# A change to a kernel

A Trainium2 kernel in raw Bass. Each change is traced through the code before it is run; then its result is given, and at the end why.

## The inputs

From the reference program:

~~~python
D_MODEL = 1024
BATCH = 1
SEQ = 1024
DEPTH = 2
CHUNK = 64
Q_BLOCK = 128
HEAD_DIM = 64
EPS = 1e-5
NEG = -1e30
A_HEADS = 4
A_V_DIM = 2 * HEAD_DIM
B_HEADS = 4
B_KV_HEADS = 2
B_GROUP = B_HEADS // B_KV_HEADS
B_WINDOW = 128
B_WIN_CHUNKS = B_WINDOW // CHUNK
C_HEADS = 4
N_ALIBI = A_HEADS + B_HEADS
D_MIX = A_HEADS * A_V_DIM + B_HEADS * HEAD_DIM + C_HEADS * HEAD_DIM
D_FF = 4 * D_MODEL
SPLIT_SIZES = (
    A_HEADS * 2 * HEAD_DIM,
    A_HEADS * 2 * HEAD_DIM,
    A_HEADS * A_V_DIM,
    B_HEADS * HEAD_DIM,
    B_KV_HEADS * HEAD_DIM,
    B_KV_HEADS * HEAD_DIM,
    C_HEADS * HEAD_DIM,
    C_HEADS * HEAD_DIM,
    C_HEADS * HEAD_DIM,
    C_HEADS,
)
D_IN = sum(SPLIT_SIZES)
kernel_name = "hybrid_diff_swa_sink_fox_block"
_drawn_inputs = setup_inputs
def setup_inputs(seed: int = 0) -> dict:
    key = jax.random.key(seed)
    ks = jax.random.split(key, 13)
    nrm = jax.random.normal
    f32 = jnp.float32
    x = nrm(ks[0], (BATCH, SEQ, D_MODEL), f32)
    w_in = nrm(ks[1], (DEPTH, D_MODEL, D_IN), f32) * D_MODEL ** -0.5
    a_lambda = 0.1 * nrm(ks[2], (DEPTH, 4, HEAD_DIM), f32)
    a_subln = 1.0 + 0.02 * nrm(ks[3], (DEPTH, A_V_DIM), f32)
    b_sinks = 0.5 * nrm(ks[4], (DEPTH, B_HEADS), f32)
    c_fbias = 3.0 + 0.5 * nrm(ks[5], (DEPTH, C_HEADS), f32)
    w_out = nrm(ks[6], (DEPTH, D_MIX, D_MODEL), f32) * D_MIX ** -0.5
    g_mix = 1.0 + 0.02 * nrm(ks[7], (DEPTH, D_MODEL), f32)
    g_mlp = 1.0 + 0.02 * nrm(ks[8], (DEPTH, D_MODEL), f32)
    w_up = nrm(ks[9], (DEPTH, D_MODEL, D_FF), f32) * D_MODEL ** -0.5
    w_down = nrm(ks[10], (DEPTH, D_FF, D_MODEL), f32) * D_FF ** -0.5
    g_final = 1.0 + 0.02 * nrm(ks[11], (D_MODEL,), f32)
    return {"x": x, "w_in": w_in, "a_lambda": a_lambda, "a_subln": a_subln, "b_sinks": b_sinks,
            "c_fbias": c_fbias, "w_out": w_out, "g_mix": g_mix, "g_mlp": g_mlp,
            "w_up": w_up, "w_down": w_down, "g_final": g_final}
def setup_inputs(seed=0):
    import zlib
    import numpy as np
    out = dict(_drawn_inputs(seed))
    spreads = {}
    factors = {'a_subln': 4.618, 'b_sinks': 37.517, 'g_final': 23.147, 'c_fbias': 22.976, 'g_mlp': 4.792}
    for name, (base, spread) in spreads.items():
        noise = np.random.default_rng([zlib.crc32(name.encode()), seed]).standard_normal(out[name].shape)
        drawn = base * np.exp(spread * noise) if base else spread * noise
        out[name] = __import__('jax').numpy.asarray(drawn.astype(out[name].dtype))
    for name, factor in factors.items():
        out[name] = (out[name] * factor).astype(out[name].dtype)
    return out
~~~

## The kernel

This version passes the check below. Parts that the changes do not touch are left out, as marked.

~~~python
import math
from contextlib import ExitStack
import numpy as np
import concourse.bass as bass
from concourse import mybir
F32 = mybir.dt.float32
F32R = mybir.dt.float32r
ALU = mybir.AluOpType
ACT = mybir.ActivationFunctionType
AX = mybir.AxisListType
P = 128
BANK = 512
KB = 1024
class Half:
    def __init__(self, index, step, units, slab=None, side=0):
        self.index, self.step, self.units, self.slab, self.side = index, step, units, slab, side
        self.blocks = sum(n for _, _, n in units)
        self.last = False
        self.used = None
        self.frees = 0
class Slot:
    def __init__(self, step, first, half):
        self.step, self.first, self.half = step, first, half
        self.values = None
# ... lines 25 to 30 stand in the diff
def hybrid_encoder(nc, x, w_in, a_lambda, a_subln, b_sinks, c_fbias, w_out, g_mix, g_mlp,
                   w_up, w_down, g_final, out):
    _, S, D = x.shape
    DEPTH = w_in.shape[0]
    HD = a_lambda.shape[2]
# ... lines 36 to 40 left out
    NC = D // P
    NQ = S // P
# ... lines 43 to 46 left out
    OFF_BQ = OFF_AV + AH * 2 * HD
# ... lines 48 to 56 left out
    ORDER = [("B", 0), ("B", 1), ("C", 0), ("C", 1), ("A", 0), ("A", 1), ("A", 2), ("A", 3)]
    PAIRS = len(ORDER)
    FIRST_A = 4
# ... lines 60 to 63 left out
    Q, K, V_ = 0, 1, 2
    SLABS = [None, (0, Q), (0, K), (0, V_), (1, Q), (2, K), (2, Q), (2, V_)]
# ... lines 66 to 70 left out
    LATE = 6
# ... lines 72 to 84 left out
    def kv_slot(p):
        return 0 if ORDER[p][0] == "B" else (p + 1) % 2
# ... lines 87 to 89 left out
    def window(t):
        p, i = t // NQ, t % NQ
        blocks = min(i + 1, 2) if ORDER[p][0] == "B" else i + 1
# ... lines 93 to 100 left out
    MIX_AT = {53: [0, 1], 54: [2, 3], 55: [4, 5], 61: [6]}
    SCALE_AT = {FIRST_A * NQ + 2 * NQ + 3: (0, 2), FIRST_A * NQ + 3 * NQ + 2: (2, 3)}
    halves, slots = [], []
    def add_half(step, units, slab=None, side=0):
        halves.append(Half(len(halves), step, units, slab, side))
        return halves[-1]
    for t in range(NT + 1):
        mine = []
        if t:
            grp, b = ORDER[(t - 1) // NQ][0], window(t - 1)[1]
            if grp == "A":
                mine = [add_half(t - 1, [(0, at, min(4, b - at))]) for at in range(0, b, 4)]
            elif 2 * b <= 4:
                mine = [add_half(t - 1, [(0, 0, b), (1, 0, b)])]
# ... lines 115 to 122 stand in the diff
    NHALF = len(halves)
    assert NHALF % 2 == 0
    mix_ready = {}
    used = 0
    for h in halves:
        if h.slab is None:
            h.used = used
            used += 1
# ... lines 131 to 134 left out
    NUSED = used
# ... lines 136 to 138 left out
    for t in range(NT):
# ... lines 140 to 142 left out
        for k, (n, s) in enumerate(now):
            if s.turns_v is not None:
                continue
            for _ in range(held - total + -(-total * (k + 1) // len(now))):
                if not todo or (todo[0][0] == OUT and n < mix_slot[todo[0][1]] + 2):
                    break
                s.pieces.append(todo.pop(0))
                held -= 1
                if not todo or todo[0][0] != s.pieces[-1][0]:
                    s.ends = s.pieces[-1][0]
                    if s.ends < IN and SLABS[s.ends][1] == V_:
# ... lines 154 to 159 stand in the diff
    for n, s in enumerate(slots):
# ... lines 161 to 167 stand in the diff
            slots[n + 2 if n2 == EXTRA + 1 else n].split.append(n2)
            if last.ends + 2 == EXTRA - 1:
                extra = slots[n + 3]
        last = s
    extra.split.append(EXTRA)
    for n, s in enumerate(slots):
        if s.ends is not None and s.ends < IN:
            p, kind = SLABS[s.ends]
# ... lines 176 to 181 left out
    for t in range(NT):
        now = [s for s in slots if s.step == t and (s.half is None or s.half.slab is None)]
        wide = phases(t) == 2
        for j in range(2):
            at = (j + 2 if len(now) >= 4 else j) if wide else 0
# ... lines 187 to 191 left out
    x_rows = x[0].rearrange("(b p) d -> p b d", p=P)
# ... lines 193 to 195 left out
    with ExitStack() as ctx:
        def sem(name):
            return ctx.enter_context(nc.semaphore(name))
        base = (nc.sbuf_base + 31) // 32 * 32
        def place(name, shape, offset, dtype=F32):
            return nc.alloc_sbuf_tensor_at(name, shape, dtype, offset=base + offset)
        W_AT, REGION_AT, PT_AT = 0, (20 * KB, 84 * KB), 148 * KB
        TMP_AT, RMS_AT, GATE_AT, X_AT, T_AT = 156 * KB, 160 * KB, 164 * KB, 168 * KB, 200 * KB
        w_raw = place("w_raw", [P, NC, P], W_AT)
        w_hi = place("w_hi", [P, 2, NC, P], W_AT + 4 * KB, F32R)
        w_lo = place("w_lo", [P, 2, NC, P], W_AT + 12 * KB, F32R)
        wide_hi = [place(f"wide_hi{r}", [P, NC, S], REGION_AT[r], F32R) for r in range(2)]
        wide_lo = [place(f"wide_lo{r}", [P, NC, S], REGION_AT[r] + 32 * KB, F32R) for r in range(2)]
        q_his = [place(f"q_hi{r}", [P, 2, S], REGION_AT[r], F32R) for r in range(2)]
        q_los = [place(f"q_lo{r}", [P, 2, S], REGION_AT[r] + 8 * KB, F32R) for r in range(2)]
        k_his = [place(f"k_hi{r}", [P, 2, S], REGION_AT[r] + 16 * KB, F32R) for r in range(2)]
        k_los = [place(f"k_lo{r}", [P, 2, S], REGION_AT[r] + 24 * KB, F32R) for r in range(2)]
        v_partss = [place(f"v_parts{r}", [P, 2, NQ, 2, P], REGION_AT[r] + 32 * KB, F32R) for r in range(2)]
        probss = [place(f"probs{r}", [P, 4, S], REGION_AT[r] + 48 * KB) for r in range(2)]
        first_rows = place("first_rows", [P, NQ, D], REGION_AT[1])
        first_sq = place("first_sq", [P, NQ, S], REGION_AT[1] + 32 * KB)
        rows = place("rows", [P, NQ, D], REGION_AT[0])
# ... lines 218 to 223 stand in the diff
        lam_raw = place("lam_raw", [P, DEPTH * 4 * HD], PT_AT + 4 * KB)
        lam_prod_place = place("lam_prod", [P, DEPTH * 2 * HD], PT_AT + 6 * KB)
        sq_sum = place("sq_sum", [P, S], TMP_AT)
        part = place("part", [P, S], TMP_AT)
# ... lines 228 to 233 stand in the diff
        cursor = [T_AT]
        def small(name, shape, dtype=F32):
            t = place(name, shape, cursor[0], dtype)
# ... lines 237 to 239 left out
        ident_raw = place("ident_raw", [P, P], PT_AT + 7 * KB)
        ident_r = small("ident_r", [P, P], F32R)
        ident = ident_r[:].bitcast(F32)
# ... lines 243 to 271 left out
        par_raw = place("par_raw", [64, P], TMP_AT)
        ps = [ctx.enter_context(nc.psum_tensor(f"ps{i}", [P, 2 * BANK], F32)) for i in range(4)]
        w_loaded = sem("w_loaded")
        w_hi_done = sem("w_hi_done")
        w_split = sem("w_split")
# ... lines 277 to 283 stand in the diff
        sq_added = sem("sq_added")
        h_hi_done = sem("h_hi_done")
        h_split = sem("h_split")
# ... lines 287 to 294 left out
        part_hi = sem("part_hi")
# ... lines 296 to 307 left out
        combined = sem("combined")
        inv_ready = sem("inv_ready")
        turned = sem("turned")
# ... lines 311 to 316 stand in the diff
        o_var = sem("o_var")
        o_rms = sem("o_rms")
        o_inv_done = sem("o_inv_done")
# ... lines 320 to 322 left out
        setup_pool = sem("setup_pool")
        setup_dve = sem("setup_dve")
        setup_act = sem("setup_act")
        setup_pe = sem("setup_pe")
        par_loaded = sem("par_loaded")
# ... lines 328 to 334 left out
        def bank_of(l, half):
            return (NHALF * l + half.index) % 2
        def at_slab(half):
# ... lines 338 to 346 stand in the diff
                for g in (g_mix, g_mlp):
                    sp.dma_start(par_raw[r:r + NC, :], g[l].rearrange("(c p) -> c p", p=P)).then_inc(par_loaded, 16)
                    r += NC
            sp.dma_start(par_raw[r:r + NC, :], g_final.rearrange("(c p) -> c p", p=P)).then_inc(par_loaded, 16)
            sp.dma_start(par_raw[NPAR:NPAR + DEPTH, :], a_subln).then_inc(par_loaded, 16)
            sp.dma_start(par_raw[NPAR + DEPTH:NPAR + 2 * DEPTH, F_ROW:P], c_fbias).then_inc(par_loaded, 16)
            def load(l, n, parts):
                if LOADS * l or not isinstance(n, int) or n:
                    sp.wait_ge(w_split, LOADS * l + n)
                for dst, src in parts:
                    sp.dma_start(dst, src).then_inc(w_loaded, 16)
# ... lines 358 to 360 left out
            for l in range(DEPTH):
                win = w_dram(w_in, l)
                def load_proj(s):
                    if s == 0:
                        return load(l, s, halves_of(win[:, :, D_IN - P:D_IN]))
                    p, kind = SLABS[s]
                    grp, n = ORDER[p]
                    if grp == "B" and kind == Q:
                        at = OFF_BQ + HD * n
                        return load(l, s, [(w_raw[:, :, g * HD:(g + 1) * HD],
                                            win[:, :, at + 2 * HD * g:at + 2 * HD * g + HD]) for g in range(2)])
                    c0 = {"A": (0, OFF_AK, OFF_AV), "B": (OFF_BQ, OFF_BK, OFF_BV), "C": (OFF_CQ, OFF_CK, OFF_CV)}[grp][kind]
                    c0 += 0 if grp == "B" else P * n
# ... lines 374 to 381 stand in the diff
                    load_proj(s)
                    if s == 4:
                        sp.wait_ge(cum_ready, l + 1)
                        sp.dma_start(cum_saved[l].rearrange("(h s) -> h s", h=CH), cum[P - CH:P]).then_inc(cum_stored, 16)
# ... lines 386 to 388 left out
                def restore(c):
                    sp.wait_ge(turned, NHALF * l + mix_ready[c])
                    sp.dma_start(xt[:, c], x_saved[:, c]).then_inc(x_back[c], 16)
# ... lines 392 to 414 left out
            for i in range(4):
                w = D // 4
                sp.wait_ge(rows_done, 2 * (i + 1))
                sp.dma_start(out_rows[:, :, i * w:(i + 1) * w], rows[:, :, i * w:(i + 1) * w]).then_inc(out_done, 16)
            sp.wait_ge(out_done, 4 * 16)
        @block.gpsimd
        def _(pool):
            pool.memset(par_raw[:], 0.0).then_inc(setup_pool, 1)
            pool.memset(ident_raw[:], 0.0).then_inc(setup_pool, 1)
            pool.memset(causal_raw[:], 0.0).then_inc(setup_pool, 1)
# ... lines 425 to 448 left out
            for l in range(DEPTH):
# ... lines 450 to 472 left out
                nc.gpsimd.tensor_tensor(xw_lo[:].rearrange("p i k n -> p (i k) n"), w_raw[:, 0:2 * NPARTIAL],
                                        xw_hi[:].rearrange("p i k n -> p (i k) n").bitcast(F32),
                                        ALU.subtract).then_inc(w_split, 1)
# ... lines 476 to 480 left out
        def _(act):
            A = nc.scalar
            def split_load(l, n):
                act.wait_ge(w_loaded, 32 * LOADS * l + 32 * n + 32)
                if n == EXTRA:
                    A.activation(xw_hi[:].rearrange("p i k n -> p (i k) n"), w_raw[:, 0:2 * NPARTIAL],
                                 ACT.Copy).then_inc(w_hi_done, 1)
# ... lines 488 to 491 left out
                A.activation(w_hi[:, w_slot(l, d)], w_raw[:], ACT.Copy).then_inc(w_hi_done, 1)
# ... lines 493 to 501 left out
            def root_mean_square(n):
                act.wait_ge(ss_done, n + 1)
                A.activation(rms_col[:], ps[2][:, 0:NQ], ACT.Sqrt, bias=eps[:, 0:1], scale=1.0 / D).then_inc(rms_done, 1)
# ... lines 505 to 516 stand in the diff
                A.activation(wide_hi[0][:, c], xt[:, c], ACT.Copy, scale=param[:, c:c + 1]).then_inc(h_hi_done, 1)
                spill(c)
                if c in (0, 3):
                    split_load(0, c // 3)
                if c >= NC // 2:
                    for b in range(2):
                        first_squares(2 * (c - NC // 2) + b)
            act.drain()
            A.activation(rms_col[:], row_sq[:], ACT.Sqrt, bias=eps[:, 0:1], scale=1.0 / D).then_inc(rms_done, 1)
            for l in range(DEPTH):
                here, there = l % 2, (l + 1) % 2
                q_hi, k_hi, v_parts, probs = q_his[there], k_his[there], v_partss[there], probss[there]
                def part_high(s):
                    p, kind = SLABS[s]
                    if kind == V_:
                        act.wait_ge(v_turned, NTURNS * l + sum(1 for z in SLABS[1:s + 1] if z[1] == V_))
                        A.activation(v_parts[:, kv_slot(p), :, 0], ps[3 if s == 3 else 1][:].rearrange("p (b d) -> p b d", d=P),
                                     ACT.Copy).then_inc(part_hi, 1)
                        return
                    act.wait_ge(evacuated, EVACS * l + s + 1)
                    dst = q_hi[:, q_slot(p)] if kind == Q else k_hi[:, kv_slot(p)]
                    A.activation(dst, part[:], ACT.Copy).then_inc(part_hi, 1)
                if l:
# ... lines 540 to 562 left out
                def exponentials(t, j):
                    p, i = t // NQ, t % NQ
                    grp, n = ORDER[p]
                    width, at = window(t)[1] * P, (2 * t + j) % 8
# ... lines 567 to 575 left out
                def half_high(half):
                    act.wait_ge(turned, NHALF * l + half.index + 1)
                    bank = bank_of(l, half)
# ... lines 579 to 584 left out
                    if NUSED * l + half.frees:
                        act.wait_ge(pt_used, NUSED * l + half.frees)
                    A.activation(pt_hi[:, bank, 0:half.blocks], src.rearrange("p (b q) -> p b q", q=P),
                                 ACT.Copy).then_inc(pt_hi_done, 1)
                def finish_o(t):
                    p, i = t // NQ, t % NQ
                    grp, n = ORDER[p]
                    act.wait_ge(o_summed, NT * l + t + 1)
                    if grp == "A":
                        if NQ * (AH * l + n) + i:
                            act.wait_ge(o_squared, NQ * (AH * l + n) + i)
                        A.activation(o_junk[:], o_out[:, p, i * P:(i + 1) * P], ACT.Square,
                                     accum_out=o_sq[:, n * NQ + i:n * NQ + i + 1]).then_inc(o_squared, 1)
                        return
                    act.wait_ge(inv_ready, NQ * FIRST_A * l + t + 1)
                    for j in range(2):
                        at = i * P + (HD * n if grp == "B" else HD * j)
                        o = o_out[:, j if grp == "B" else p, at:at + HD]
                        e = A.activation(o, o, ACT.Copy, scale=inv_sum[:, (2 * t + j) % 8:(2 * t + j) % 8 + 1])
                    e.then_inc(o_normed, 1)
                def rms_of_heads(n0, n1):
                    act.wait_ge(o_var, 3 * l + (1 if n0 == 0 else n0))
                    A.activation(o_inv[:, n0 * NQ:n1 * NQ], o_inv[:, n0 * NQ:n1 * NQ], ACT.Sqrt).then_inc(o_rms, 1)
# ... lines 608 to 620 stand in the diff
                        split_load(l, n)
                    if s.step in SCALE_AT and s.first:
                        rms_of_heads(*SCALE_AT[s.step])
                if slots[-1].summed is not None:
                    finish_o(slots[-1].summed)
                finish_o(NT - 1)
# ... lines 627 to 638 left out
                def next_weights(k, j):
                    act.wait_ge(w_loaded, 32 * (LOADS * l + FFN_LOAD + 2) + 32 * k + 32)
                    act.wait_ge(slab_done, DONE * l + FFN_DONE + 1 + k)
                    A.activation(w_hi[:, w_slot(l, FFN_DONE + j)], w_raw[:], ACT.Copy).then_inc(w_hi_done, 1)
                def hidden(g, m, j):
# ... lines 644 to 646 left out
                    A.activation(u_hi[:, 2 * m + j], ring[j][:], ACT.Copy).then_inc(relu_sq, 1)
# ... lines 648 to 683 left out
        def _(dve):
# ... lines 685 to 701 left out
            dve.wait_ge(setup_pe, 1)
            V.tensor_copy(param[:], ps[1][:, 0:64])
            dve.wait_ge(setup_pool, 7)
# ... lines 705 to 707 left out
            def split_load(l, n):
                dve.wait_ge(w_hi_done, LOADS * l + n + 1)
                j = w_slot(l, load_done(n))
                V.tensor_tensor(w_lo[:, j], w_raw[:], w_hi[:, j].bitcast(F32), ALU.subtract).then_inc(w_split, 1)
            def h_low(count, hi, lo, c, gain):
                dve.wait_ge(h_hi_done, count)
                V.scalar_tensor_tensor(out=lo[:, c], in0=xt[:, c], scalar=param[:, gain:gain + 1],
                                       in1=hi[:, c].bitcast(F32), op0=ALU.mult, op1=ALU.subtract).then_inc(h_split, 1)
# ... lines 716 to 718 left out
            for c in range(NC):
                dve.wait_ge(x_turned, c + 1)
                V.tensor_copy(xt[:, c], ps[2 + c % 2][:]).then_inc(x_ready, 1)
# ... lines 722 to 727 left out
            dve.wait_ge(setup_pool, 8)
            lam_prod = lam_prod_place[:].rearrange("p (a d) -> p a d", d=HD)
            V.tensor_reduce(lam_dot[:], lam_prod, AX.X, ALU.add).then_inc(setup_dve, 1)
            for n in range(DEPTH):
                for p in range(2):
                    for j in range(2):
                        at = 4 * n + 2 * p + j
# ... lines 735 to 737 left out
            for n in range(DEPTH):
                lam_init = 0.8 - 0.6 * math.exp(-0.3 * n)
                for c in range(AH):
                    V.tensor_scalar(mix_gain[:, n * NC + c:n * NC + c + 1], param[:, NPAR + n:NPAR + n + 1],
                                    1.0 - lam_init, None, ALU.mult)
            V.drain()
            for l in range(DEPTH):
                here, there = l % 2, (l + 1) % 2
                q_hi, q_lo, k_hi, k_lo = q_his[there], q_los[there], k_his[there], k_los[there]
                v_parts, probs = v_partss[there], probss[there]
                def evacuate(s):
                    dve.wait_ge(slab_done, DONE * l + s + 1)
                    if s > 1:
                        dve.wait_ge(split_done, NSPLIT * l + s - 1)
                    p, kind = SLABS[s]
                    src = ps[s % 2 if s < 4 else 1]
                    if kind == Q:
                        e = V.scalar_tensor_tensor(out=part[:], in0=src[:], scalar=q_scale[:, p:p + 1], in1=inv_rms[:],
                                                   op0=ALU.mult, op1=ALU.mult)
                    else:
                        e = V.tensor_tensor(part[:], src[:], inv_rms[:], ALU.mult)
                    e.then_inc(evacuated, 1)
                def part_low(s):
                    p, kind = SLABS[s]
                    dve.wait_ge(part_hi, NSPLIT * l + s)
                    if kind == V_:
                        e = V.tensor_tensor(v_parts[:, kv_slot(p), :, 1], ps[3 if s == 3 else 1][:].rearrange("p (b d) -> p b d", d=P),
                                            v_parts[:, kv_slot(p), :, 0].bitcast(F32), ALU.subtract)
                    elif kind == Q:
                        e = V.tensor_tensor(q_lo[:, q_slot(p)], part[:], q_hi[:, q_slot(p)].bitcast(F32), ALU.subtract)
                    else:
                        e = V.tensor_tensor(k_lo[:, kv_slot(p)], part[:], k_hi[:, kv_slot(p)].bitcast(F32), ALU.subtract)
# ... lines 770 to 773 left out
                V.tensor_tensor(cum[96:P], ps[0][96:P], inv_rms[96:P], ALU.mult).then_inc(evacuated, 1)
# ... lines 775 to 797 left out
                def biased_max(t, ph):
                    p, i = t // NQ, t % NQ
                    grp, n = ORDER[p]
                    k0, blocks = window(t)
# ... lines 802 to 828 left out
                    if grp == "B":
                        for j in range(2):
                            at = 4 * l + 2 * p + j
# ... lines 832 to 836 left out
                def combine(t):
# ... lines 838 to 846 left out
                    V.scalar_tensor_tensor(out=probs[:, (2 * t) % 4, 0:width], in0=probs[:, (2 * t + 1) % 4, 0:width],
                                           scalar=lam_ratio[:, c:c + 1], in1=probs[:, (2 * t) % 4, 0:width],
                                           op0=ALU.mult, op1=ALU.add).then_inc(combined, 1)
# ... lines 850 to 856 left out
                def half_low(half):
                    dve.wait_ge(pt_hi_done, NHALF * l + half.index + 1)
                    bank = bank_of(l, half)
                    src = ps[2][:, BANK * bank:BANK * bank + half.blocks * P]
                    if half.slab is not None:
                        c = chunk_of(half.slab)
                        V.scalar_tensor_tensor(out=wide_lo[here][:, half.slab, at_slab(half)], in0=src,
                                               scalar=mix_gain[:, NC * l + c:NC * l + c + 1],
                                               in1=wide_hi[here][:, half.slab, at_slab(half)].bitcast(F32),
                                               op0=ALU.mult, op1=ALU.subtract).then_inc(pt_split, 1)
# ... lines 867 to 872 stand in the diff
                    dve.wait_ge(pt_used, NUSED * l + max(h.used + 1 for h in halves if h.step == t))
                    at = BANK * (t % 2)
                    if grp == "A":
                        V.tensor_reduce(o_out[:, p, i * P:(i + 1) * P],
# ... lines 877 to 882 stand in the diff
                    else:
                        dst = o_out[:, p, i * P:(i + 1) * P].rearrange("p (m e) -> p m e", e=HD)
                    V.tensor_reduce(dst, both, AX.X, ALU.add).then_inc(o_summed, 1)
                def variances(n0, n1):
# ... lines 887 to 891 left out
                    V.scalar_tensor_tensor(out=o_inv[:, h], in0=o_sq[:, h], scalar=1.0 / P, in1=o_inv[:, h],
                                           op0=ALU.mult, op1=ALU.add).then_inc(o_var, 1)
# ... lines 894 to 896 left out
                def add_out(k):
                    dve.wait_ge(x_back[k], 16 * (l + 1))
                    dve.wait_ge(slab_done, DONE * l + OUT + k + 1)
                    V.tensor_tensor(xt[:, k], ps[1][:], xt[:, k], ALU.add).then_inc(evacuated, 1)
                dve.wait_ge(x_spilled, 16 * NC * (l + 1))
                for s in slots:
# ... lines 903 to 916 left out
                    if s.ended is not None and s.ended < IN and s.turns_v is None:
                        part_low(s.ended)
                    if s.ends is not None:
                        if s.ends < IN:
                            evacuate(s.ends)
                        else:
# ... lines 923 to 930 stand in the diff
                        variances(*SCALE_AT[t])
                    if t - 1 in SCALE_AT and s.first:
                        invert_heads(*SCALE_AT[t - 1])
                sum_values(NT - 1)
# ... lines 935 to 944 left out
                for f, c in enumerate(OFIN):
# ... lines 946 to 951 left out
                    V.tensor_tensor(xt[:, c], ps[FINAL_OUT_PS[f]][:], xt[:, c], ALU.add).then_inc(evacuated, 1)
# ... lines 953 to 958 left out
                def next_weights(k, j):
                    dve.wait_ge(w_hi_done, LOADS * l + FFN_LOAD + 3 + k)
                    z = w_slot(l, FFN_DONE + j)
                    V.tensor_tensor(w_lo[:, z], w_raw[:], w_hi[:, z].bitcast(F32), ALU.subtract).then_inc(w_split, 1)
                def hidden(g, m, j):
# ... lines 964 to 967 left out
                    V.tensor_tensor(u_lo[:, 2 * m + j], ring[j][:], u_hi[:, 2 * m + j].bitcast(F32),
                                    ALU.subtract).then_inc(u_split, 1)
# ... lines 970 to 976 left out
                with dve.Fori(0, GROUPS - 1) as g:
                    up(g)
                    with dve.Fori(0, NC // 2) as m:
                        for j in range(2):
                            dve.wait_ge(slab_done, DONE * l + FFN_DONE + 16 * g + 2 * m + (NC + j + 1))
                            V.tensor_tensor(xt[:, 2 * m + j], ps[j][:], xt[:, 2 * m + j], ALU.add).then_inc(evacuated, 1)
                            next_weights(16 * g + 2 * m + (NC + j), j)
                up(GROUPS - 1)
                for k in range(NC):
                    dve.wait_ge(slab_done, DONE * l + FFN_DONE + 16 * (GROUPS - 1) + NC + k + 1)
                    V.tensor_tensor(xt[:, k], ps[k % 2][:], xt[:, k], ALU.add).then_inc(evacuated, 1)
# ... lines 988 to 1000 left out
        def _(pe):
            T = nc.tensor
            def turn(src, dst, count, done):
                for b in range(count):
                    tr = T.transpose(dst[:, b * P:(b + 1) * P], src[:, b * P:(b + 1) * P], ident)
                tr.then_inc(done, 1)
            def sum_squares(n):
                pe.wait_ge(sq_added, NC * n + NC)
                for b in range(NQ):
                    mm = T.matmul(ps[2][:, b:b + 1], sq_sum[:, b * P:(b + 1) * P], ones[:], start=True, stop=True)
                mm.then_inc(ss_done, 1)
            def spread_rms(n):
                pe.wait_ge(rms_inverted, n + 1)
                for b in range(NQ):
                    mm = T.matmul(ps[2][:, b * P:(b + 1) * P], rms_col[:, b:b + 1].to_broadcast([P, P]), ident,
                                  start=True, stop=True)
                mm.then_inc(rms_spread, 1)
            def accumulate(p, w0, w1, h0, h1, start, stop):
                for n, (w, h) in enumerate(((w0, h0), (w0, h1), (w1, h0))):
                    for t in range(S // BANK):
# ... lines 1021 to 1037 stand in the diff
                q_hi, q_lo, k_hi, k_lo = q_his[there], q_los[there], k_his[there], k_los[there]
                v_parts, probs = v_partss[there], probss[there]
                def piece(s, c, p):
                    j = w_slot(l, s)
                    mm = accumulate(p, w_hi[:, j, c], w_lo[:, j, c], h_hi[:, c], h_lo[:, c], c == 0, c == NC - 1)
                    if c == NC - 1:
                        mm.then_inc(slab_done, 1)
                def project(s):
                    pe.wait_ge(w_split, LOADS * l + s + 1)
                    if EVACS * l + s > 1:
                        pe.wait_ge(evacuated, EVACS * l + s - 1)
                    for c in range(NC):
                        if s == 1 and c == NC // 2:
                            spread_rms(2 * l)
                        if s == 0:
# ... lines 1053 to 1058 stand in the diff
                            turn_x(c + 2)
                        if c < NC:
                            pe.wait_ge(h_split, c + 1)
                            if c == 0:
# ... lines 1063 to 1076 left out
                def scores(t, ph):
                    p, i = t // NQ, t % NQ
                    grp = ORDER[p][0]
                    k0, blocks = window(t)
# ... lines 1081 to 1086 left out
                    for n, (q, k) in enumerate(((q_hi, k_hi), (q_hi, k_lo), (q_lo, k_hi))):
                        for j in range(2):
                            half = slice(j * HD, (j + 1) * HD)
                            mm = T.matmul(ps[0][:, BANK * j:BANK * j + key1 - key0], q[half, q_slot(p), i * P:(i + 1) * P],
                                          k[half, kv_slot(p), k0 * P + key0:k0 * P + key1],
                                          start=(n == 0), stop=(n == 2 and not masked))
                    if masked:
                        for j in range(2):
                            mm = T.matmul(ps[0][:, BANK * j + key1 - key0 - P:BANK * j + key1 - key0], ident_r[:], causal[:],
                                          start=False, stop=True)
                    mm.then_inc(scored, 1)
                def dense(pieces):
                    for s, c in pieces:
# ... lines 1100 to 1117 left out
                        mm = accumulate(1, w_hi[:, j, chunk_of(c)], w_lo[:, j, chunk_of(c)], wide_hi[here][:, c],
                                        wide_lo[here][:, c], c == 0, c == LATE - 1)
                        if c == LATE - 1:
                            mm.then_inc(slab_done, 1)
                def turn_half(half):
                    if NHALF * l + half.index > 1:
                        pe.wait_ge(pt_split, NHALF * l + half.index - 1)
                    bank = bank_of(l, half)
                    if half.slab is not None:
                        if half.slab < FIRST_A:
                            pe.wait_ge(o_normed, NQ * FIRST_A * l + NQ * (half.slab + 1 if half.slab >= 2 else 2))
                        else:
                            pe.wait_ge(o_scaled, AH * l + half.slab - FIRST_A + 1)
                        src = o_out[:, half.slab]
                    elif ORDER[half.step // NQ][0] == "A":
                        pe.wait_ge(combined, NQ * AH * l + half.step - NQ * FIRST_A + 1)
                    at = BANK * bank
                    for j, b0, n in half.units:
                        if half.slab is None:
                            src = probs[:, (2 * half.step + j) % 4]
                            if ORDER[half.step // NQ][0] != "A":
                                pe.wait_ge(exp_done, 2 * NT * l + 2 * half.step + j + 1)
                        for b in range(b0, b0 + n):
                            tr = T.transpose(ps[2][:, at:at + P], src[:, b * P:(b + 1) * P], ident)
                            at += P
                    tr.then_inc(turned, 1)
                def values(half):
                    t = half.step
                    p, i = t // NQ, t % NQ
                    grp = ORDER[p][0]
                    k0, blocks = window(t)
                    pe.wait_ge(pt_split, NHALF * l + half.index + 1)
                    if i == 0:
                        pe.wait_ge(split_done, NSPLIT * l + slab_of(p, V_))
                    if half.units[0][:2] == (0, 0) and NT * l + t >= 2:
# ... lines 1153 to 1158 stand in the diff
                        for b in range(b0, b0 + n):
                            T.matmul(o.rearrange("p (h e) -> p h e", h=2), pt_hi[:, bank, at],
                                     v_parts[:, kv_slot(p), k0 + b, :, e], start=(b == 0), stop=False)
                            mm = T.matmul(o[:, 0:w], pt_lo[:, bank, at], v_parts[:, kv_slot(p), k0 + b, 0, e],
# ... lines 1163 to 1168 stand in the diff
                                      wide_lo[here][:, slab], start, stop)
                for s in slots:
                    t = s.step
                    early = max(min(2, len(s.pieces)), len(s.pieces) - 1)
                    if s.first and t < NT:
                        scores(t, 0)
                    if s is slots[0]:
                        pe.wait_ge(evacuated, EVACS * l + 4)
                        turn(part, ps[3], NQ, v_turned)
                    if s.turns_v is not None:
                        pe.wait_ge(evacuated, EVACS * l + slab_of(s.turns_v, V_) + 1)
                        turn(part, ps[1], NQ, v_turned)
                    dense(s.pieces[:early])
# ... lines 1182 to 1187 stand in the diff
                            pe.wait_ge(w_split, LOADS * l + EXTRA + 2)
                        for slab in (0, 1) if s.first else (2, 3):
                            out_piece(4, slab, 0, slab == 0, False)
# ... lines 1191 to 1210 left out
                for f, k in enumerate(OFIN):
# ... lines 1212 to 1218 left out
                    if k < NPARTIAL:
                        for i in range(2):
                            mm = accumulate(p, xw_hi[:, i, k], xw_lo[:, i, k], wide_hi[here][:, LATE + i],
                                            wide_lo[here][:, LATE + i], i == 0, i == 1)
                        mm.then_inc(last_done, 1)
                        continue
                    pe.wait_ge(w_split, LOADS * l + OUT + k + 2)
                    for slab in range(NC):
                        mm = out_piece(k, slab, p, slab == 0, slab == NC - 1)
                    mm.then_inc(slab_done, 1)
                f_hi, f_lo = wide_hi[there], wide_lo[there]
                u_hi, u_lo = wide_hi[here], wide_lo[here]
                def up(g, m, j, between=None):
# ... lines 1232 to 1235 left out
                    for n, c in enumerate(OFIN):
# ... lines 1237 to 1240 left out
                        mm = accumulate(j, w_hi[:, z, c], w_lo[:, z, c], f_hi[:, c], f_lo[:, c], n == 0, n == NC - 1)
                    mm.then_inc(slab_done, 1)
                def down(g, m, j):
# ... lines 1244 to 1248 left out
                    for c in range(NC):
                        if c == NC - 1:
                            pe.wait_ge(u_split, GROUPS * NC * l + NC * g + NC)
                        mm = accumulate(j, w_hi[:, z, c], w_lo[:, z, c], u_hi[:, c], u_lo[:, c], c == 0, c == NC - 1)
# ... lines 1253 to 1277 left out
def kernel(**inputs):
# ... lines 1279 to 1282 left out
    for name in _INS:
        a = np.ascontiguousarray(inputs[name])
        arrays[f"in_{name}_dram"] = a
        args.append(nc.dram_tensor(f"in_{name}_dram", a.shape, mybir.dt.from_np(a.dtype), kind="ExternalInput").ap())
    shape = inputs["x"].shape
    args.append(nc.dram_tensor("out_0_dram", shape, F32, kind="ExternalOutput").ap())
# ... lines 1289 to 1291 left out
~~~

## The check

Each version is built for the chip and then run in the instruction-level simulator with its race detector on. The run must end, and the outputs must be finite and agree with the reference within bounds. A version can fail by a data race, a semaphore race, a deadlock, NaN or inf, wrong values, a read of memory that it has not written, or a refusal by the build. The simulator fills memory that was never written with NaN and refuses most reads of bytes that still belong to an earlier tile.

## Change 1, to the kernel above

~~~diff
--- before.py
+++ after.py
@@ -25,6 +25,7 @@
         self.pieces, self.ends, self.ended, self.split = [], None, None, []
         self.turns_v = None
         self.summed = None
+        self.unfold = None
         self.stored = None
         self.exps = []
         self.second = False
@@ -115,8 +116,17 @@
             else:
                 mine = [add_half(t - 1, [(j, at, min(4, b - at))]) for j in range(2) for at in range(0, b, 4)]
             mine[-1].last = True
-        for slab in MIX_AT.get(t, []):
-            mine += [add_half(None, [(0, 4 * side, 4)], slab, side) for side in range(2)]
+        extra = [(slab, side) for slab in MIX_AT.get(t, []) for side in range(2)]
+        if extra and len(mine) == 2:
+            second_half = halves.pop()
+            mine.pop()
+            mine.append(add_half(None, [(0, 4 * extra[0][1], 4)], *extra[0]))
+            second_half.index = len(halves)
+            halves.append(second_half)
+            mine.append(second_half)
+            extra = extra[1:]
+        for slab, side in extra:
+            mine.append(add_half(None, [(0, 4 * side, 4)], slab, side))
         for k, half in enumerate(mine or [None]):
             slots.append(Slot(t, k == 0, half))
     MIX_LAST = [add_half(None, [(0, 4 * side, 4)], NC - 1, side) for side in range(2)]
@@ -154,6 +164,8 @@
                         slots[n + 1].turns_v = SLABS[s.ends][0]
                     break
     assert not todo and not held, (todo, held)
+    def folds(t):
+        return ORDER[t // NQ][0] == "C"
     def load_of(done):
         return done if done < EXTRA else done + 1
     last = None
@@ -161,7 +173,12 @@
         s.values = last.half if last and last.half and last.half.slab is None else None
         if s.values and s.values.last:
             s.summed = s.values.step
-        s.stored = last.summed if last else None
+        s.unfold = last.summed if last and last.summed is not None and folds(last.summed) else None
+        s.stored = []
+        if last and last.unfold is not None:
+            s.stored.append(last.unfold)
+        if last and last.summed is not None and not folds(last.summed):
+            s.stored.append(last.summed)
         if last and last.ends is not None:
             s.ended = last.ends
             n2 = load_of(last.ends + 2)
@@ -218,6 +235,7 @@
         turn_in = [place(f"turn_in{i}", [P, S], REGION_AT[0] + (48 + 4 * i) * KB) for i in range(2)]
         pt_hi = place("pt_hi", [P, 2, 4, P], PT_AT, F32R)
         pt_lo = place("pt_lo", [P, 2, 4, P], PT_AT + 4 * KB, F32R)
+        pt_both = place("pt_both", [P, 2, 2, 4, P], PT_AT, F32R)
         ring = [place("ring0", [P, S], PT_AT), place("ring1", [P, S], PT_AT + 4 * KB)]
         gate_tmp = place("gate_tmp", [P, S], PT_AT)
         causal_raw = place("causal_raw", [P, P], PT_AT)
@@ -228,6 +246,7 @@
         xw_hi = place("xw_hi", [P, 2, NPARTIAL, P], RMS_AT, F32R)
         inv_rms = place("inv_rms", [P, S], RMS_AT)
         cum = place("cum", [P, S], GATE_AT)
+        fold = place("fold", [P, 2 * P], GATE_AT)
         xw_lo = place("xw_lo", [P, 2, NPARTIAL, P], GATE_AT, F32R)
         o_out = place("o_out", [P, PAIRS, S], X_AT)
         xt = place("xt", [P, NC, S], X_AT)
@@ -277,7 +296,7 @@
         slab_done = sem("slab_done")
         last_done = sem("last_done")
         evacuated = sem("evacuated")
-        x_loaded = [sem(f"x_loaded{i}") for i in range(NC)]
+        x_loaded = [sem(f"x_loaded{i}") for i in range(4)]
         x_turned = sem("x_turned")
         x_ready = sem("x_ready")
         squared = sem("squared")
@@ -311,6 +330,8 @@
         pt_hi_done = sem("pt_hi_done")
         pt_split = sem("pt_split")
         pt_used = sem("pt_used")
+        folded = sem("folded")
+        unfolded = sem("unfolded")
         o_summed = sem("o_summed")
         o_normed = sem("o_normed")
         o_squared = sem("o_squared")
@@ -338,9 +359,7 @@
             return slice(half.side * BANK, (half.side + 1) * BANK)
         @block.sync
         def _(sp):
-            def load_x(c):
-                sp.dma_start(first_rows[:, :, c * P:(c + 1) * P], x_rows[:, :, c * P:(c + 1) * P]).then_inc(x_loaded[c], 16)
-            load_x(0)
+            sp.dma_start(first_rows[:, :, 0:D // 4], x_rows[:, :, 0:D // 4]).then_inc(x_loaded[0], 16)
             sp.wait_ge(setup_pool, 1)
             r = 0
             for l in range(DEPTH):
@@ -374,8 +393,6 @@
                     load(l, s, halves_of(win[:, :, c0:c0 + P]))
                 load_proj(0)
                 if l == 0:
-                    for c in range(2, NC, 2):
-                        load_x(c)
                     sp.dma_start(lam_raw[:], a_lambda.rearrange("(o l) k d -> o (l k d)", o=1).to_broadcast([P, DEPTH * 4 * HD])).then_inc(bc_loaded, 16)
                     sp.dma_start(sink_raw[:], b_sinks.rearrange("(o l) h -> o (l h)", o=1).to_broadcast([P, DEPTH * BH])).then_inc(bc_loaded, 16)
                 for s in range(1, IN):
@@ -505,12 +522,13 @@
             def rms_to_rows(n):
                 act.wait_ge(rms_spread, n + 1)
                 A.activation(inv_rms[:], ps[2][:], ACT.Copy).then_inc(rms_out, 1)
-            for c in range(1, NC, 2):
-                act.dma_start(first_rows[:, :, c * P:(c + 1) * P], x_rows[:, :, c * P:(c + 1) * P]).then_inc(x_loaded[c], 16)
+            for i in range(1, 4):
+                w = D // 4
+                act.dma_start(first_rows[:, :, i * w:(i + 1) * w], x_rows[:, :, i * w:(i + 1) * w]).then_inc(x_loaded[i], 16)
             def first_squares(b):
                 if b == 0:
-                    for c in range(NC):
-                        act.wait_ge(x_loaded[c], 16)
+                    for i in range(4):
+                        act.wait_ge(x_loaded[i], 16)
                 A.activation(first_sq[:, b], first_rows[:, b], ACT.Square, accum_out=row_sq[:, b:b + 1])
             for c in range(NC):
                 act.wait_ge(x_ready, c + 1)
@@ -608,13 +626,13 @@
                 for s in slots:
                     if s.ended is not None and s.ended < IN:
                         part_high(s.ended)
-                    ahead = s.half and s.half.slab is None and s.step > FIRST_A * NQ and s.step % NQ >= 4
+                    ahead = s.half and s.half.slab is None and s.step % NQ >= 4
                     if ahead:
                         half_high(s.half)
                     for j in s.exps:
                         exponentials(s.step, j)
-                    if s.stored is not None:
-                        finish_o(s.stored)
+                    for t in s.stored:
+                        finish_o(t)
                     if s.half and not ahead:
                         half_high(s.half)
                     for n in s.split:
@@ -867,6 +885,11 @@
                         return
                     V.tensor_tensor(pt_lo[:, bank, 0:half.blocks], src.rearrange("p (b q) -> p b q", q=P),
                                     pt_hi[:, bank, 0:half.blocks].bitcast(F32), ALU.subtract).then_inc(pt_split, 1)
+                def fold_values(t):
+                    dve.wait_ge(pt_used, NUSED * l + max(h.used + 1 for h in halves if h.step == t))
+                    at = BANK * (t % 2)
+                    V.tensor_reduce(fold[:], ps[3][:, at:at + 4 * P].rearrange("p (m h q) -> p m q h", m=2, h=2), AX.X,
+                                    ALU.add).then_inc(folded, 1)
                 def sum_values(t):
                     p, i = t // NQ, t % NQ
                     grp, n = ORDER[p]
@@ -877,6 +900,8 @@
                                         ps[3][:, at:at + 2 * P].rearrange("p (h e) -> p e h", h=2), AX.X,
                                         ALU.add).then_inc(o_summed, 1)
                         return
+                    if grp == "C":
+                        dve.wait_ge(unfolded, 2 * NQ * l + t - 2 * NQ + 1)
                     both = ps[3][:, at:at + 4 * HD].rearrange("p (m h e) -> p m e h", h=2, e=HD)
                     if grp == "B":
                         dst = o_out[:, 0:2, i * P + HD * n:i * P + HD * n + HD]
@@ -923,8 +948,13 @@
                             add_out(s.ends - OUT)
                     if s.half:
                         half_low(s.half)
+                    if s.unfold is not None:
+                        sum_values(s.unfold)
                     if s.summed is not None:
-                        sum_values(s.summed)
+                        if folds(s.summed):
+                            fold_values(s.summed)
+                        else:
+                            sum_values(s.summed)
                     if l == 0 and t == NQ and s.first:
                         lambdas()
                     if t in SCALE_AT and s.first:
@@ -1021,17 +1051,17 @@
                         mm = T.matmul(ps[p][:, bass.ts(t, BANK)], w, h[:, bass.ts(t, BANK)],
                                       start=(start and n == 0), stop=(stop and n == 2))
                 return mm
+            pe.wait_ge(setup_pool, 6)
+            pe.wait_ge(par_loaded, 16 * (2 * DEPTH + 3))
+            T.transpose(ps[1][:, 0:64], par_raw[:], ident_raw[0:64, 0:64]).then_inc(setup_pe, 1)
             def turn_x(c):
-                pe.wait_ge(x_loaded[c], 16)
+                if c % 2 == 0:
+                    pe.wait_ge(x_loaded[c // 2], 16)
                 if c >= 2:
                     pe.wait_ge(x_ready, c - 1)
                 for b in range(NQ):
                     tr = T.transpose(ps[2 + c % 2][:, b * P:(b + 1) * P], first_rows[:, b, c * P:(c + 1) * P], ident_raw[:])
                 tr.then_inc(x_turned, 1)
-            pe.wait_ge(setup_pool, 6)
-            turn_x(0)
-            pe.wait_ge(par_loaded, 16 * (2 * DEPTH + 3))
-            T.transpose(ps[1][:, 0:64], par_raw[:], ident_raw[0:64, 0:64]).then_inc(setup_pe, 1)
             for l in range(DEPTH):
                 here, there = l % 2, (l + 1) % 2
                 h_hi, h_lo = wide_hi[here], wide_lo[here]
@@ -1053,6 +1083,7 @@
                             pe.wait_ge(h_split, 2 * NC * l + c + 1)
                         piece(s, c, s % 2)
                 if l == 0:
+                    turn_x(0)
                     turn_x(1)
                     for c in range(NC + 3):
                         if c + 2 < NC:
@@ -1153,6 +1184,16 @@
                         pe.wait_ge(o_summed, NT * l + t - 1)
                     bank, at = bank_of(l, half), 0
                     w = P if grp == "A" else HD
+                    if grp == "C":
+                        for j, b0, n in half.units:
+                            o = ps[3][:, BANK * (t % 2) + 2 * P * j:BANK * (t % 2) + 2 * P * (j + 1)]
+                            for b in range(b0, b0 + n):
+                                mm = T.matmul(o.rearrange("p (h q) -> p h q", h=2),
+                                              v_parts[:, kv_slot(p), k0 + b, :, j * HD:(j + 1) * HD], pt_both[:, :, bank, at],
+                                              start=(b == 0), stop=(b == blocks - 1))
+                                at += 1
+                        mm.then_inc(pt_used, 1)
+                        return
                     for j, b0, n in half.units:
                         o = ps[3][:, BANK * (t % 2) + 2 * w * j:BANK * (t % 2) + 2 * w * (j + 1)]
                         e = slice(0, P) if grp == "A" else slice(j * HD, (j + 1) * HD)
@@ -1163,6 +1204,12 @@
                                           start=False, stop=(b == blocks - 1))
                             at += 1
                     mm.then_inc(pt_used, 1)
+                def turn_values(t):
+                    pe.wait_ge(folded, 2 * NQ * l + t - 2 * NQ + 1)
+                    at = BANK * (t % 2)
+                    for j in range(2):
+                        tr = T.transpose(ps[3][:, at + P * j:at + P * (j + 1)], fold[:, j * P:(j + 1) * P], ident)
+                    tr.then_inc(unfolded, 1)
                 def out_piece(k, slab, p, start, stop):
                     j = w_slot(l, OUT + k)
                     return accumulate(p, w_hi[:, j, chunk_of(slab)], w_lo[:, j, chunk_of(slab)], wide_hi[here][:, slab],
@@ -1182,6 +1229,8 @@
                     if s.second:
                         scores(t, 1)
                     dense(s.pieces[early:])
+                    if s.unfold is not None:
+                        turn_values(s.unfold)
                     if t == NT:
                         if s.first:
                             pe.wait_ge(scores_read, NPHASE * (l + 1))
~~~

### Trace

1. Hunks in order.
- Slot gains `unfold`.
- When a step has two value halves, a mix half is slotted between them.
- `folds(t)` picks group C. `s.stored` becomes a list.
- `pt_both` aliases `pt_hi`/`pt_lo` at PT_AT. `fold` [P, 256] sits at GATE_AT, over `cum` and `xw_lo`.
- `x_loaded` shrinks from 8 semaphores to 4, with 256-column loads: one on sync, three on ACT.
- `folded` and `unfolded` are new semaphores.
- `first_squares` waits on four semaphores.
- `ahead` covers all groups. ACT loops over `s.stored`.
- DVE gains `fold_values`, and C's `sum_values` waits `unfolded`.
- The PE setup transpose moves before `turn_x(0)`. C gets its own matmul in `values`, followed by `turn_values`.

2. Mix interleave. At t=53 the halves belong to step 52 (A, 5 blocks, units 4 and 1). `halves.pop()` removes the second, `add_half` takes its index e+1, and the second gets `second_half.index = len(halves)` = e+2. Indices still match list order. The new order is h0, M00, h1, M01, M10, M11; formerly h0, h1, M00, M01, M10, M11. M01 stays fourth, so slab 0 completes in the same slot. At 61, h0, M, h1, M also ends with M. `.last` was set on h1 beforehand and goes with it. `h.used` is numbered afterwards from the list.

3. Do h0 and h1 clash, now that both have the same parity in `bank_of`? `half_high` waits `pt_used` to `half.frees`, and the values of h0 are issued in slot M, before h1's slot. `turn_half(h1)` waits `pt_split` to index-1, which covers h0. The computation of `frees` is left out; the order admits a valid count and shows no cycle.

4. x loading. sync loads columns 0:256 and ACT loads i=1..3, each on its own semaphore, so 16 means a whole DMA. `turn_x(c)` waits `x_loaded[c // 2]` at even c, and odd c follows on the same PE queue: c=0,1 use load 0, c=6,7 use load 3. `first_squares` waits all four. The removed head `turn_x(0)` is now in `if l == 0`, after the waits for `setup_pool` 6 and `par_loaded`, so `ident_raw` is ready. DVE waits `setup_pe` before `x_turned`, which matches the new PE order.

5. `pt_both`: one part is 2*4*128*4 = 4096 bytes. `pt_both[:, 0]` is therefore `pt_hi` and `pt_both[:, 1]` is `pt_lo` at +4 KB, F32R in each. `values` waits `pt_split` index+1, which DVE increments after `pt_hi_done`, so both parts have been written. The matmul's `pt_used` gates reuse of both.

6. C matmul. Stationary `v_parts[:, kv_slot(p), k0 + b, :, j*HD:(j+1)*HD]` is [128, 2, 64], i.e. 128 columns (high/low, d). Moving `pt_both[:, :, bank, at]` is [128, 2, 128], 256 columns. Output is 128 partitions by 256 columns. j=0 takes columns 0:256 and j=1 takes 256:512, exactly one bank. The operand dtypes agree and lie in SBUF; the output is PSUM fp32. The Trainium skill's PSUM page says a start clears the whole bank's bits. Does j=1's start damage j=0? For i=0 (b=1) and i=1 the single half runs all of j=0, then j=1. For i=7 the units are (0,0,4), (0,4,4), (1,0,4), (1,4,4). Group j=0 is always finished before j=1 starts, and only bits are cleared, not data.

7. Arithmetic. The bank holds sums v_e times p_h. `"p (m h q) -> p m q h"` sums h, leaving `fold[(e d), (j q)]`. Each `turn_values` transpose gives [q, (e d)] at `at + P*j`. `sum_values` reads 4*64 = 256 columns as (m, h=e, d) and sums e into o_out [q, m, d]. All four products are included, so the values are right.
The reduction writes `fold[:]` [P, 256] from a [P, 2, 128] result. Element counts and order agree. Whether the builder insists on equal rank is not shown; it stays a risk.

8. Who else uses `fold`'s bytes? `cum` goes to DRAM by `sp.dma_start(cum_saved...)` after load 4. The first fold is for t=16, in step 18's slot, after scores that need slabs 5 and 6, whose loads follow that DMA on sync. Completion is `cum_stored`; its waiter is in lines left out, as are C's gate reads. C's softmax at step 16 needs the gate values to have come back, which would imply that wait, but the line is not printed. `xw_lo` is written at EXTRA, long after t=31's transposes; layer 1's `cum` write is DVE's own, later still.

9. Reuse of `fold` between steps. Half 16 is at step 18's predecessor slot 17; values(16) and `fold_values(16)` are in slot 18. `turn_values(16)` is in 19a, ahead of the left-out tail where values are presumably issued; values(17) falls in 19a. `fold_values(17)` waits `pt_used` from values(17). The TensorE page states that matmuls complete in program order, so transposes issued before that increment have finished reading `fold`.

10. PSUM `ps[3]`. values(18) first runs in 19b and waits `o_summed` >= 17, i.e. sum(16), which DVE does in 19a. values(25) in 27a needs sum(23): its last values are in slot 25, unfold in 26, sum in 26. values(33) in step 35 needs sum(31), done in 34a. No wait points forward. While DVE reads bank t%2, PE writes the other. `turn_values` overwrites the bank only after `folded`.

11. Order at the ends of C. In 34a, s.unfold = 31 and s.summed = 32. DVE does `sum_values(31)` first, then 32, so the plain `o_summed` counts hold; `stored` is [31, 32] in the next slot. Counts: `folded` and `unfolded` rise 16 per layer, and 2*NQ = 16; t=16 waits 1 and t=31 waits 16.

12. Could the delayed `finish_o` meet overwritten `inv_sum`? It has eight columns, four steps. t=16 finishes in 19b, and step 20 is the first to reuse its columns. The widest delay is about three steps, so this holds.

13. `ahead` in B and C. `half_high` waits `turned` of the same slot. `turn_half` waits `exp_done` of half.step, the previous step, whose exponentials were in earlier slots. `turn_values` needs DVE's previous slot only. `o_normed` is waited on only by mix halves, which are not `ahead`. No cycle forms.

14. Weighing. No printed line gives a certain fault. The riskiest new access is `fold` over `cum` and across successive steps. `fold_values`' wait on `pt_used` closes the step-to-step reuse, and the gate round trip very likely closes the other. Left over are the reduce's output rank, the multi-dimensional stationary operand and the unseen readers of `s.stored`. The forecast is a pass.

Verdict before the run: it passes the check (chance of passing: 75 in 100).

### Result

The version was refused by the build.

~~~text
AssertionError: matmul: the stationary operand (lhsT) lowers to [[4096, 128], [128, 2], [1, 64]], which must be a [K, M] pattern with exactly one free dimension (got 3 dims including the partition dim); slice or rearrange lhsT so its free dims merge (the compiler back end: "RHS AP can only have one free dimension")
  line 1338, in kernel: hybrid_encoder(nc, *args)
  line 1030, in hybrid_encoder: @block.tensor
  line 1243, in _: values(s.values)
  line 1191, in values: mm = T.matmul(o.rearrange("p (h q) -> p h q", h=2),
~~~

## Trying a fix

The build refuses the stationary operand of C's new matmul in `values`. `v_parts` is `[P, 2, NQ, 2, P]`, a row of 4096 elements. The slice `v_parts[:, kv_slot(p), k0 + b, :, j * HD:(j + 1) * HD]` takes the high and low parts 128 elements apart, with 64 columns of each: `[128, 2], [1, 64]`. A step of 128 after a run of 64 cannot merge into one free dimension. The added C branch set this off; previously `v_parts` was the moving operand. A repair can put high and low of one head side by side. Slicing alone cannot do so, and separate matmuls would give up the joint product. So C's two writers, `part_high` and `part_low`, can store (head, part, column), and the matmul then reads one run of 128.

~~~diff
--- before.py
+++ after.py
@@ -354,4 +354,10 @@
         def w_slot(l, done):
             return (DONE * l + done) % 2
+        def v_width(p):
+            return HD if ORDER[p][0] == "C" else P
+        def v_side(v_parts, p, e):
+            if ORDER[p][0] == "C":
+                return v_parts[:, kv_slot(p)].rearrange("p b j c -> p (b j) c")[:, :, e * HD:(e + 1) * HD]
+            return v_parts[:, kv_slot(p), :, e]
         def bank_of(l, half):
             return (NHALF * l + half.index) % 2
@@ -549,5 +555,5 @@
                     if kind == V_:
                         act.wait_ge(v_turned, NTURNS * l + sum(1 for z in SLABS[1:s + 1] if z[1] == V_))
-                        A.activation(v_parts[:, kv_slot(p), :, 0], ps[3 if s == 3 else 1][:].rearrange("p (b d) -> p b d", d=P),
+                        A.activation(v_side(v_parts, p, 0), ps[3 if s == 3 else 1][:].rearrange("p (b d) -> p b d", d=v_width(p)),
                                      ACT.Copy).then_inc(part_hi, 1)
                         return
@@ -780,6 +786,6 @@
                     dve.wait_ge(part_hi, NSPLIT * l + s)
                     if kind == V_:
-                        e = V.tensor_tensor(v_parts[:, kv_slot(p), :, 1], ps[3 if s == 3 else 1][:].rearrange("p (b d) -> p b d", d=P),
-                                            v_parts[:, kv_slot(p), :, 0].bitcast(F32), ALU.subtract)
+                        e = V.tensor_tensor(v_side(v_parts, p, 1), ps[3 if s == 3 else 1][:].rearrange("p (b d) -> p b d", d=v_width(p)),
+                                            v_side(v_parts, p, 0).bitcast(F32), ALU.subtract)
                     elif kind == Q:
                         e = V.tensor_tensor(q_lo[:, q_slot(p)], part[:], q_hi[:, q_slot(p)].bitcast(F32), ALU.subtract)
@@ -1190,5 +1196,5 @@
                             for b in range(b0, b0 + n):
                                 mm = T.matmul(o.rearrange("p (h q) -> p h q", h=2),
-                                              v_parts[:, kv_slot(p), k0 + b, :, j * HD:(j + 1) * HD], pt_both[:, :, bank, at],
+                                              v_parts[:, kv_slot(p), k0 + b, j, :], pt_both[:, :, bank, at],
                                               start=(b == 0), stop=(b == blocks - 1))
                                 at += 1
~~~

The operand now lowers to one free dimension of 128 columns. Their order, high 64 then low 64, is what `turn_values` and C's `sum_values` expect. The writers cover the same slot bytes under the same semaphores, and groups A and B keep their layout. The hidden risks are the rank of `fold[:]` in the reduction, where other reductions match ranks, and left-out waits around `cum`. Neither looks certain, so a pass is somewhat likelier than not. Chance of passing: 72 in 100.

The patched version read memory that it had not written, or went out of bounds.

~~~text
RuntimeError: Attempt to read data for sbuf tensor pt_both_75 (id: 32) accessed memory that's potentially conflicting with
  - pt_hi_73 (line 218, 
~~~

### A second try, on top of the first

The first fault is gone: the build accepts the operand, and the run reaches a second fault that the first one hid. The message, cut after `line 218`, names a read of sbuf tensor `pt_both_75` whose bytes may conflict with `pt_hi_73`. The change added `pt_both = place(...)` at `PT_AT`, over `pt_hi` and `pt_lo`. `half_high` writes the high parts through `pt_hi` and `half_low` writes the low parts through `pt_lo`, but C's matmul reads both through `pt_both`. Addresses and waits agree, yet the bytes belong to other tensors, and nothing is ever written through `pt_both`. A repair has to make writer and reader one tensor. Keeping `pt_both` as the only placement, with `pt_hi` and `pt_lo` as its two slices, does so and leaves every use unchanged.

~~~diff
--- before.py
+++ after.py
@@ -234,7 +234,6 @@
         rows = place("rows", [P, NQ, D], REGION_AT[0])
         turn_in = [place(f"turn_in{i}", [P, S], REGION_AT[0] + (48 + 4 * i) * KB) for i in range(2)]
-        pt_hi = place("pt_hi", [P, 2, 4, P], PT_AT, F32R)
-        pt_lo = place("pt_lo", [P, 2, 4, P], PT_AT + 4 * KB, F32R)
         pt_both = place("pt_both", [P, 2, 2, 4, P], PT_AT, F32R)
+        pt_hi, pt_lo = pt_both[:, 0], pt_both[:, 1]
         ring = [place("ring0", [P, S], PT_AT), place("ring1", [P, S], PT_AT + 4 * KB)]
         gate_tmp = place("gate_tmp", [P, S], PT_AT)
~~~

Both slices keep the shape `[P, 2, 4, P]` and the old addresses, so the printed subscripts and bitcasts still hold, and the C matmul reads what its own tensor wrote. Group B fills four blocks in each bank before C begins, also after `ring` has used the space. The remaining risks are `fold` over `cum`, whose waits are partly left out, and C's values, which no run has yet compared. A pass is likelier than not. Chance of passing: 77 in 100.

The patched version passed the check.

The pass confirms both repairs together: C's head-major layout and the two slices of `pt_both`. It does not test either alone, and it was not run on a chip. The first repair cures the refusal; the second keeps addresses, shapes and waits and changes only which tensor owns the bytes. In the printed code the instructions therefore do the same as before it, so the second repair only quiets the simulator's check and mends no fault that a chip would meet. Nothing of the change is given up. "leaves every use unchanged" is shown for the printed uses; left-out ones were a guess.

## Why change 1 failed

Two rules decide the case. The first is the build's: outside DoubleRow, a stationary operand has one free dimension, so its free dims must merge, while a moving operand such as `pt_both[:, :, bank, at]` may keep two. The second is the simulator's: it refuses most reads of bytes through a tensor other than the one that wrote them; a shared address and a met wait do not suffice.

Before the change the stationary operands in `values` were `pt_hi[:, bank, at]` and `pt_lo[:, bank, at]`, one run of 128 columns each, and `v_parts` with its gap was only moving. Each part was also read under the name through which `half_high` or `half_low` had written it.

On a chip. The build refuses this version, so no program exists and nothing reaches a chip.

The trace in hindsight. Step 6 went wrong. It wrote the stationary slice as `[128, 2, 64]`, "i.e. 128 columns", and closed on dtype, memory and bank size. It assumed that a count of 128 columns is enough and never worked out the steps. Step 14 did list "the multi-dimensional stationary operand" as a leftover, but ranked `fold` above it and did not follow it up. Its claim that no printed line gives a certain fault is false: the slice printed in C's matmul is that fault.

Step 5 checked addresses and waits of `pt_both` and concluded that both parts had been written. It did not ask through which tensor, and the first try repeated that omission.

Step 12 miscounted. "About three steps" holds for t=16, but t=23 is summed in slot 25, unfolded in 26 and stored in the first slot of 27. That is four steps later, where `(2 * t + j) % 8` returns to the same `inv_sum` columns. The patched version keeps that schedule and passes.

The reduce into `fold[:]`, doubted in step 7, also stands in the patched version, so it is no fault there.

To carry over. When a change gives a matmul a new stationary operand, be it another tensor or another slice, write out the steps and counts of its slice and check that all free dims merge into one; a correct column count does not show that. When it places a second tensor over the same bytes, check for the simulator's sake that each read goes through the tensor that wrote the bytes; slices of one tensor meet this.
